# A change to a kernel

A Trainium2 kernel in raw Bass. Each change is traced through the code before it is run; then its result is given, and at the end why.

## The inputs

From the reference program:

~~~python
D_MODEL = 1024
BATCH = 1
SEQ = 256
DEPTH = 2
MOBA_HEADS = 8
HEAD_DIM = D_MODEL // MOBA_HEADS
ROT_DIM = HEAD_DIM // 4
ROPE_THETA = 500000.0
MOBA_BLOCK = 256
MOBA_TOPK = 3
MOBA_Q_CHUNK = 32
DSA_HEADS = 8
DSA_KV_HEADS = 2
DSA_TOPK_MAX = 256
DSA_Q_CHUNK = 128
IDX_HEADS = 8
IDX_DIM = 64
IDX_ROT_DIM = IDX_DIM // 4
D_FF = -(-8 * D_MODEL // (3 * 256)) * 256
MOBA_W = MOBA_HEADS * HEAD_DIM
DSA_QW = DSA_HEADS * HEAD_DIM
DSA_KVW = DSA_KV_HEADS * HEAD_DIM
IDX_QW = IDX_HEADS * IDX_DIM
IN_SIZES = (MOBA_W, MOBA_W, MOBA_W, DSA_QW, DSA_KVW, DSA_KVW, IDX_QW, IDX_DIM, IDX_HEADS, D_MODEL, D_MODEL)
N_IN = 3 * MOBA_W + DSA_QW + 2 * DSA_KVW + IDX_QW + IDX_DIM + IDX_HEADS + 2 * D_MODEL
N_MOD = 6
NORM_EPS = 1e-6
NEG_INF = -1e30
kernel_name = "hybrid_moba_dsa_gated_block"
_drawn_inputs = setup_inputs
def setup_inputs(seed: int = 0) -> dict:
    key = jax.random.key(seed)
    ks = jax.random.split(key, 16)
    f32 = jnp.float32
    x = jax.random.normal(ks[0], (BATCH, SEQ, D_MODEL), f32)
    c = jax.random.normal(ks[1], (BATCH, D_MODEL), f32)
    offset = jax.random.randint(ks[2], (BATCH, 1), 0, 4096, dtype=jnp.int32)
    positions = (offset + jnp.arange(SEQ, dtype=jnp.int32)[None, :]).astype(jnp.int32)
    def nrm(k, shape, fan_in):
        return jax.random.normal(k, shape, f32) * (fan_in ** -0.5)
    def gain(k):
        return 1.0 + 0.05 * jax.random.normal(k, (DEPTH, D_MODEL), f32)
    return {
        "x": x,
        "c": c,
        "positions": positions,
        "w_ada": nrm(ks[3], (DEPTH, D_MODEL, N_MOD * D_MODEL), D_MODEL),
        "b_ada": 0.01 * jax.random.normal(ks[4], (DEPTH, N_MOD * D_MODEL), f32),
        "g_pre_mix": gain(ks[5]),
        "g_post_mix": gain(ks[6]),
        "w_in": nrm(ks[7], (DEPTH, D_MODEL, N_IN), D_MODEL),
        "w_out": nrm(ks[8], (DEPTH, D_MODEL, D_MODEL), D_MODEL),
        "g_pre_ffn": gain(ks[9]),
        "g_post_ffn": gain(ks[10]),
        "w_gate": nrm(ks[11], (DEPTH, D_MODEL, D_FF), D_MODEL),
        "w_up": nrm(ks[12], (DEPTH, D_MODEL, D_FF), D_MODEL),
        "w_down": nrm(ks[13], (DEPTH, D_FF, D_MODEL), D_FF),
    }
def setup_inputs(seed=0):
    import zlib
    import numpy as np
    out = dict(_drawn_inputs(seed))
    spreads = {}
    factors = {}
    for name, (base, spread) in spreads.items():
        noise = np.random.default_rng([zlib.crc32(name.encode()), seed]).standard_normal(out[name].shape)
        drawn = base * np.exp(spread * noise) if base else spread * noise
        out[name] = __import__('jax').numpy.asarray(drawn.astype(out[name].dtype))
    for name, factor in factors.items():
        out[name] = (out[name] * factor).astype(out[name].dtype)
    return out
~~~

## The kernel

This version passes the check below. Parts that the changes do not touch are left out, as marked.

~~~python
from contextlib import ExitStack
import numpy as np
import concourse.bass as bass
from concourse import mybir
P = 128
D = 1024
SEQ = 256
DEPTH = 2
TT = SEQ // P
KT = D // P
DH = 128
HALF = DH // 4 // 2
IH, IDH = 8, 64
IHALF = IDH // 4 // 2
# ... lines 15 to 17 left out
EPS = 1e-6
# ... lines 19 to 23 left out
SMALL = IDH + IH
HALF_QI = IH * IDH // 2
FIRST_COLS = (SMALL + HALF_QI, HALF_QI)
N_CHUNK = 15
# ... lines 28 to 31 left out
OUT_UNIT = 1 + 2 * (N_CHUNK - 1)
FFN_UNIT = OUT_UNIT + KT // 2
UNITS = FFN_UNIT + 3 * N_FF
RAW, RING = 3, 5
PIECE = 1024
# ... lines 37 to 44 stand in the diff
I32 = mybir.dt.int32
ALU = mybir.AluOpType
ACT = mybir.ActivationFunctionType
SH1, SC1, GT1, SH2, SC2, GT2 = range(6)
def up_unit(j):
    return FFN_UNIT + (3 * j - 1 if j else 0)
# ... lines 51 to 59 stand in the diff
    rest, parts = 2 * np.pi, []
    for low in (9, 21, 33, 45):
        part = np.floor(rest * 2.0 ** low) / 2.0 ** low
# ... lines 63 to 65 left out
RSQRT_BITS = float(0x5F3759DF - 2 ** 22 - 2 ** 31)
NEWTON = 3
ROUND = 1.5 * 2.0 ** 23
PI_IN = 3.1415925
SPLITS = {2: [u + RING for u in (0, 1, 2)], 3: [u + RING for u in (3, 4)]} \
# ... lines 71 to 80 left out
        return (2, 3, 3, 2, 3, 2, 3, 2, 2, 2, 0), (4, 8)
    return (1, 1, 1, 1, 1, 1, 1, 1, 0, 0, 0), (9,)
# ... lines 83 to 89 stand in the diff
    (l, mid, of, t) for mid in (True, False) for t in range(TT) for of in ("yx" if mid or l + 1 < DEPTH else "y"))]
OWN_NORMS = [n for n, (l, _, of, t) in enumerate(NORMS) if of == "x"]
POOL_NORMS = [n for n in range(len(NORMS)) if n not in OWN_NORMS]
def last_norm(n):
# ... lines 94 to 100 stand in the diff
        def sem(name):
            return ctx.enter_context(nc.semaphore(name))
        ps = ctx.enter_context(nc.psum_tensor("ps", [P, 8, 512], F32))
        QKT, SCO, PTB, OUT = 4, 5, 6, 7
        sb("to_whole_kilobytes", [P, 224])
        raw = sb("raw", [P, RAW, UNIT])
        w_hi = sb("w_hi", [P, RING, UNIT], F32R)
# ... lines 108 to 110 left out
        t_hi = sb("t_hi", [P, KT, SEQ], F32R)
        t_lo = sb("t_lo", [P, KT, SEQ], F32R)
# ... lines 113 to 120 left out
        junk = hbuf[:, 2, :]
        kiw = sb("kiw", [P, TT, SMALL])
        kid = sb("kid", [P, TT, 2, IDH])
        kiT = sb("kiT", [P, SEQ])
        region = sb("region", [P, 4 * SEQ])
        c_rows = region[:, :]
        qiT = region[:, :].rearrange("p (b n) -> p b n", b=4)
        sx = region[:, 0:3 * P]
# ... lines 129 to 135 stand in the diff
        ffn_s = relu[:, :, 0:256]
        score = sb("score", [P, 3 * P])
        keep = sb("keep", [P, 3 * P])
        ffn_m = sb("ffn_m", [P, TT, 256])
        rope_a, rope_b = ffn_m[:, 0, :], ffn_m[:, 1, :]
        const = sb("const", [P, N_CONST])
        ident = const[:, 0:P]
        causal = const[:, P:4 * P]
        inv_freq = const[:, 4 * P:4 * P + HALF]
        ones = sb("ones", [P, P])
        pos = sb("pos", [P, TT], I32)
        cT = sb("cT", [P, KT])
        cs = sb("cs", [P, KT])
        cols = sb("cols", [P, 3, KT])
        first_scale = sb("first_scale", [P, KT])
        first_shift = sb("first_shift", [P, 2, KT])
        posf = sb("posf", [P, TT])
        ang = sb("ang", [P, 7, TT, HALF])
# ... lines 154 to 160 left out
        ssq = sb("ssq", [P, TT])
        rstd = sb("rstd", [P, TT])
        rms = sb("rms", [P, TT, 2])
# ... lines 164 to 167 left out
        s_const = sem("const_landed")
        s_x = sem("x_landed")
# ... lines 170 to 173 left out
        s_first = [sem(f"first_block_landed{i}") for i in range(FIRST_RING)]
# ... lines 175 to 179 left out
        s_ang = sem("angles")
# ... lines 181 to 183 left out
        s_own_rstd = sem("own_rstd_ready")
        s_cs = sem("silu_c")
        s_sin = sem("sines")
        s_hi = sem("hi_split")
        s_pj = sem("pj_copied")
# ... lines 189 to 194 left out
        s_sq = sem("squares_summed")
# ... lines 196 to 206 left out
        s_adause = sem("ada_used")
# ... lines 208 to 214 stand in the diff
        s_qT = sem("qk_turned")
        s_logit = sem("index_logits")
        s_sco = sem("scores")
        s_prT = sem("prob_turned")
        s_av = sem("head_out")
# ... lines 220 to 230 stand in the diff
        N_MM, N_ROPE, N_QT, N_TURN, N_SPLIT = 2 * N_CHUNK, N_CHUNK, N_CHUNK - 2, 12 + 2 * N_FF, 12 + 2 * N_FF
        first_at = (mixed[:, :, :].rearrange("p t n -> p (t n)"),
# ... lines 233 to 240 stand in the diff
            return {"h1": -4, "mix": 0, "h2": 4, "m": 8}[kind] + i + 1
        def is_head(c):
            return FIRST_HEAD <= c < N_CHUNK
# ... lines 244 to 254 left out
        def inverse_rms(engine, link, t, done):
            u, y, e = rms[:, t, 0:1], rstd[:, t:t + 1], rms[:, t, 1:2]
            link(engine.tensor_scalar(u, ssq[:, t:t + 1], EPS, 0.5, ALU.add, ALU.mult))
            link(engine.tensor_scalar(y.bitcast(I32), u.bitcast(I32), -0.5, RSQRT_BITS, ALU.mult, ALU.add))
            for step in range(NEWTON):
                link(engine.tensor_scalar(e, y, u, y, ALU.mult, ALU.mult))
                ins = engine.tensor_scalar(y, e, 1.5, y, ALU.subtract, ALU.mult)
                if step < NEWTON - 1:
                    link(ins)
            ins.then_inc(done, 1)
        def wait_rstd(eng, n):
            if n in OWN_NORMS:
                eng.wait_ge(s_own_rstd, OWN_NORMS.index(n) + 1)
            else:
                eng.wait_ge(s_rstd, POOL_NORMS.index(n) + 1)
        def wait_multiplied(eng, U):
            l, u = U // UNITS, U % UNITS
            if u in used_units[l]:
                eng.wait_ge(s_used, l * N_USED + used_units[l].index(u) + 1)
            elif u < OUT_UNIT:
                c = [chunk_units(l, c)[-1] for c in range(N_CHUNK)].index(u)
                eng.wait_ge(s_mm, l * N_MM + mm_no(c, 1))
# ... lines 277 to 283 left out
        block = ctx.enter_context(nc.Block())
        @block.sync
        def _(sp):
            pieces = [0]
            def load_unit(l, u):
# ... lines 289 to 291 left out
                if U >= RAW:
                    sp.wait_ge(s_lo, U - RAW + 1)
                n = unit_cols(U // UNITS, U % UNITS)
                sp.dma_start(raw[:, U % RAW, 0:n], w_stream[U // UNITS, U % UNITS, :, 0:n]).then_inc(s_raw[U % RAW], 16)
            def load_pieces(count):
                for _ in range(count):
                    n = pieces[0]
                    l, part = MADE[n // KT]
                    dst, landed, _ = piece_at(n)
                    if n >= ADA_RING:
                        sp.wait_ge(s_adause, n - ADA_RING + 1)
                    k = n % KT
# ... lines 304 to 312 stand in the diff
                    load_unit(0, i)
                    continue
                if i >= FIRST_RING:
                    sp.wait_ge(s_mod, i - FIRST_RING + 1)
                    sp.wait_ge(s_first_sh, i - FIRST_RING + 1)
                sp.dma_start(first_at[i % FIRST_RING], ada_first[i, :, :]).then_inc(s_first[i % FIRST_RING], 16)
# ... lines 319 to 341 left out
            for t in range(TT):
                for i in range(2):
                    sp.wait_ge(s_final, 2 * t + i + 1)
                    sp.dma_start(out[t, :, 512 * i:512 * i + 512],
                                 x[:, t, 512 * i:512 * i + 512]).then_inc(s_out, 16)
            sp.wait_ge(s_out, 2 * 16 * TT)
        @block.gpsimd
        def _(pool):
            links = [0]
            def link(ins):
                ins.then_inc(s_pool, 1)
                links[0] += 1
                pool.wait_ge(s_pool, links[0])
            zeroed = [0]
            def seed(buf, l, part, landed):
# ... lines 357 to 359 left out
                pool.dma_start(buf[0:1, :], b_ada[l:l + 1, part * D:(part + 1) * D]).then_inc(landed, 16)
            def reduce(n, i):
                pool.wait_ge(s_adause, KT * (n + 1))
                nc.gpsimd.partition_all_reduce(acc[:, :], tables[i][:, :], P, bass.bass_isa.ReduceOp.add).then_inc(s_reduced, 1)
# ... lines 364 to 413 left out
            pool.wait_ge(s_mod, KT)
            pool.wait_ge(s_first_sh, KT)
# ... lines 416 to 447 left out
        def _(act):
            def split_hi(l, u):
                U = l * UNITS + u
                if U >= DEPTH * UNITS:
                    return
                n = unit_cols(U // UNITS, U % UNITS)
                act.wait_ge(s_raw[U % RAW], 16 * (U // RAW + 1))
                if U >= RING:
                    wait_multiplied(act, U - RING)
# ... lines 457 to 463 stand in the diff
                    nc.scalar.activation(kiw[:, t, :], src[:, 0:SMALL], ACT.Copy)
                    nc.scalar.activation(pj[:, 1, t, 0:HALF_QI], src[:, SMALL:FIRST_COLS[0]], ACT.Copy).then_inc(s_pj, 1)
                    return
                dst = pj[:, c % 3, t, :]
                if c == 1:
                    nc.scalar.activation(dst[:, HALF_QI:2 * HALF_QI], src[:, 0:HALF_QI], ACT.Copy).then_inc(s_pj, 1)
                    return
                if c == 4:
                    act.wait_ge(s_iT, l * 3 + 3)
                elif c == 5:
                    act.wait_ge(s_qT, l * N_QT + 1)
                elif c > 5:
                    act.wait_ge(s_gated, l * HEADS + last_head(c - 3) + 1)
                if c == 2:
                    nc.scalar.activation(dst[:, 0:256], src[:, 0:256], ACT.Copy)
                    nc.scalar.activation(vb[:, t, :], src[:, 256:512], ACT.Copy).then_inc(s_pj, 1)
                elif not is_pair(c):
                    nc.scalar.activation(dst[:, 0:384], src[:, 0:384], ACT.Copy)
                    nc.scalar.activation(dst[:, 384:512], src[:, 384:512], ACT.Tanh, scale=0.5).then_inc(s_pj, 1)
                else:
                    d = dst.rearrange("p (h a n) -> p h a n", h=2, a=2)
                    q = src.rearrange("p (h a n) -> p h a n", h=2, a=2)
                    nc.scalar.activation(d[:, :, 0, :], q[:, :, 0, :], ACT.Copy)
                    nc.scalar.activation(d[:, :, 1, :], q[:, :, 1, :], ACT.Tanh, scale=0.5).then_inc(s_pj, 1)
# ... lines 488 to 498 left out
            def copy_probT(l, v):
# ... lines 500 to 504 left out
                nc.scalar.activation(probT, ps[:, PTB, 0:3 * P], ACT.Copy).then_inc(s_pT, 1)
            def copy_qkT(l, c):
                act.wait_ge(s_qT, l * N_QT + c - 1)
                if c == 2:
                    nc.scalar.activation(kbT[:, :], ps[:, QKT, :], ACT.Copy).then_inc(s_qkT, 1)
# ... lines 510 to 512 left out
                nc.scalar.activation(qkT[:, :], ps[:, QKT, :], ACT.Copy).then_inc(s_qkT, 1)
            def copy_index(l):
                act.wait_ge(s_iT, l * 3 + 1)
                nc.scalar.activation(kiT[:, :], ps[:, OUT, 0:SEQ], ACT.Copy).then_inc(s_iqk, 1)
                for i, bank in enumerate((QKT, PTB)):
                    act.wait_ge(s_iT, l * 3 + 2 + i)
                    nc.scalar.activation(region[:, 512 * i:512 * i + 512], ps[:, bank, :], ACT.Copy).then_inc(s_iqk, 1)
# ... lines 520 to 526 left out
            def act_hi(l, kind, i, dst, src):
                act.wait_ge(s_turn, l * N_TURN + turn_no(kind, i))
                nc.scalar.activation(dst, src, ACT.Copy).then_inc(s_act_hi, 1)
# ... lines 530 to 540 left out
            def sum_squares(n):
                l, mid, of, t = NORMS[n]
                count = 4 * l + (0 if mid else 2) + t + 1
                if of == "y":
                    act.wait_ge(s_y, count)
                elif l < 0:
                    act.wait_ge(s_x, 16)
                else:
                    act.wait_ge(s_xup, count)
                if n > 1:
                    wait_rstd(act, last_norm(n))
                if n:
                    act.wait_ge(s_sq, n)
                src = x[:, t, :] if of == "x" else ps[:, 2 * t:2 * t + 2, :].rearrange("p b n -> p (b n)")
                dst = junk if l >= 0 else ps[:, 0:2, :].rearrange("p b n -> p (b n)")
                nc.scalar.activation(dst, src, ACT.Square, scale=float(D) ** -0.5,
                                     accum_out=ssq[:, t:t + 1]).then_inc(s_sq, 1)
            def border(l, mid):
                to, kind = (l, "h2") if mid else (l + 1, "h1")
                own = [n for n, norm in enumerate(NORMS) if norm[:2] == (l, mid)]
                for n in own:
                    if l >= 0 and NORMS[n][2:] == ("x", 1):
                        h_hi(to, kind, 0)
                    sum_squares(n)
# ... lines 565 to 586 stand in the diff
                        split_hi(l, u)
                copy_chunk(l, 1, 0)
# ... lines 589 to 602 stand in the diff
                    if s in (3, 4):
# ... lines 604 to 606 left out
                    elif s - 1 < N_CHUNK:
# ... lines 608 to 610 left out
                    if s < N_CHUNK:
                        split_hi(l, SPLITS[s][-1])
                    if s >= N_CHUNK - 1:
                        mix_hi(l, s - N_CHUNK + 1)
                    if is_pair(s - 2):
                        softmax_exp(l, vhead(s - 2, 1))
                    if s >= N_CHUNK:
# ... lines 618 to 624 stand in the diff
                    ahead, behind = up_splits(j)
                    for u in ahead[:1]:
                        split_hi(l, u)
                    if j == 1:
                        m_hi_split(l, 0, 1)
                    for t in range(TT):
# ... lines 631 to 637 left out
                        nc.scalar.activation(ffn_s[:, t, :], ps[:, QKT + t, 0:256], ACT.Silu).then_inc(s_silu, 1)
# ... lines 639 to 645 left out
        def _(dve):
            links = [0]
            def link(ins):
                ins.then_inc(s_dve, 1)
                links[0] += 1
                dve.wait_ge(s_dve, links[0])
            def split_lo(l, u):
                U = l * UNITS + u
                if U >= DEPTH * UNITS:
                    return
                n = unit_cols(U // UNITS, U % UNITS)
                dve.wait_ge(s_hi, U + 1)
                nc.vector.tensor_tensor(w_lo[:, U % RING, 0:n], raw[:, U % RAW, 0:n],
                                        w_hi[:, U % RING, 0:n].bitcast(F32), ALU.subtract).then_inc(s_lo, 1)
            pieces = [0]
            def add_pieces(many):
                for _ in range(many):
# ... lines 663 to 667 left out
                    src, landed, count = piece_at(m)
                    dve.wait_ge(landed, count)
                    if m:
                        dve.wait_ge(s_adause, m)
# ... lines 672 to 677 stand in the diff
                if k:
                    dve.wait_ge(s_first_sh, k)
# ... lines 680 to 693 stand in the diff
                                        ALU.subtract).then_inc(s_first_lo, 1)
            def make_table(n):
                table, extra = ((gate_t, 0.0), (scale_t, 1.0))[(n - 1) % 2]
                dve.wait_ge(s_gain, 16 * n)
                nc.vector.scalar_tensor_tensor(out=table[:, :], in0=acc[:, :], scalar=extra, in1=table[:, :],
                                               op0=ALU.add, op1=ALU.mult).then_inc(s_table, 1)
            def rotate(src, dst, heads, width, cos, sin, done):
# ... lines 701 to 703 left out
                for t in range(TT):
# ... lines 705 to 707 left out
                    ins = nc.vector.tensor_tensor(b[:, t], src[:, t], sn, ALU.mult)
                link(ins)
                for t in range(TT):
# ... lines 711 to 715 left out
                    ins = nc.vector.tensor_tensor(x2, a1[:, :, half:], b1[:, :, 0:half], ALU.add)
                ins.then_inc(s_roped, 1)
                dve.wait_ge(s_roped, done)
            def rope(l, c):
                done = l * N_ROPE + c + 1
                if c == 0 and l == 0:
                    dve.wait_ge(s_rope_t, 1)
                dve.wait_ge(s_pj, l * N_MM + (3 if c == 0 else 2 * c + 2))
                if c == 0:
# ... lines 725 to 727 left out
                    src = kiw[:, :, 0:2 * IHALF].rearrange("p t (h w) -> p t h w", h=1)
# ... lines 729 to 752 left out
            def gate_head(l, c, b):
# ... lines 754 to 761 left out
                cols = slice(h * DH, (h + 1) * DH)
                for t in range(TT):
                    dst = gtmp[:, t, :] if merge else mixed[:, t, cols]
                    ins = nc.vector.scalar_tensor_tensor(out=dst, in0=ps[:, OUT, t * P:(t + 1) * P],
                                                         scalar=rinv[:, t:t + 1], in1=gates[:, t, :],
                                                         op0=ALU.mult, op1=ALU.mult)
                if merge:
                    link(ins)
                    ins = nc.vector.tensor_tensor(mixed[:, :, cols], mixed[:, :, cols], gtmp, ALU.add)
                ins.then_inc(s_gated, 1)
                dve.wait_ge(s_gated, l * HEADS + v + 1)
            def add_index(l, i):
                dve.wait_ge(s_relu, 4 * l + i + 1)
                for b in range(2):
                    for t, cols in enumerate((slice(0, P), slice(P, 3 * P))):
                        first = i == 0 and b == 0
                        ins = nc.vector.scalar_tensor_tensor(
# ... lines 779 to 811 left out
            def normed(l, mid, t):
                n = NORMS.index((l, mid, "x", t))
                if n in OWN_NORMS:
                    dve.wait_ge(s_sq, n + 1)
                    inverse_rms(nc.vector, link, t, s_own_rstd)
                wait_rstd(dve, n)
                dve.wait_ge(s_dve, made[t])
                for i in range(2):
                    cols = slice(512 * i, 512 * i + 512)
                    shift = shift_t[:, cols]
                    nc.vector.scalar_tensor_tensor(out=hbuf[:, t, cols], in0=hbuf[:, t, cols],
                                                   scalar=rstd[:, t:t + 1], in1=shift,
                                                   op0=ALU.mult, op1=ALU.add).then_inc(s_h, 1)
            def gated(l, mid, t):
                dve.wait_ge(s_sq, NORMS.index((l, mid, "y", t)) + 1)
                nc.vector.tensor_tensor(hbuf[:, t, :], ps[:, 2 * t:2 * t + 2, :].rearrange("p b n -> p (b n)"),
                                        gate_t[:, :], ALU.mult).then_inc(s_dve, 1)
                links[0] += 1
                made[t] = links[0]
            def added(l, mid, t):
                wait_rstd(dve, NORMS.index((l, mid, "y", t)))
                dve.wait_ge(s_dve, made[t])
                if not mid and l + 1 == DEPTH:
                    for i in range(2):
                        cols = slice(512 * i, 512 * i + 512)
                        nc.vector.scalar_tensor_tensor(out=x[:, t, cols], in0=hbuf[:, t, cols], scalar=rstd[:, t:t + 1],
                                                       in1=x[:, t, cols], op0=ALU.mult, op1=ALU.add).then_inc(s_final, 1)
                    return
                nc.vector.scalar_tensor_tensor(out=x[:, t, :], in0=hbuf[:, t, :], scalar=rstd[:, t:t + 1],
                                               in1=x[:, t, :], op0=ALU.mult, op1=ALU.add).then_inc(s_xup, 1)
                dve.wait_ge(s_xup, 4 * l + (0 if mid else 2) + t + 1)
            made = [0, 0]
            def border(l, mid):
                to, kind = (l, "h2") if mid else (l + 1, "h1")
                more = to < DEPTH
                gated(l, mid, 0)
                added(l, mid, 0)
                if more:
                    dve.wait_ge(s_table, 4 * l + (2 if mid else 4))
                    scaled(0)
                    dve.wait_ge(s_shift, 2 * l + (1 if mid else 2))
                    normed(l, mid, 0)
                gated(l, mid, 1)
                if more:
                    h_lo(to, kind, 0)
                added(l, mid, 1)
                if more:
                    scaled(1)
                    normed(l, mid, 1)
# ... lines 861 to 887 stand in the diff
                        split_lo(l, u)
                    add_pieces(sum(MIX_PIECES[1]))
                for s in range(2, N_CHUNK + 1):
# ... lines 891 to 894 left out
                    if s - 1 < N_CHUNK:
                        rope(l, s - 1)
                    if s in (3, 4):
# ... lines 898 to 904 stand in the diff
                    if s in TOP_STEPS:
# ... lines 906 to 935 left out
                for j in range(N_FF):
# ... lines 937 to 943 left out
                    for t in range(TT):
# ... lines 945 to 950 left out
                        nc.vector.tensor_tensor(ffn_m[:, t, :], ffn_s[:, t, :], ps[:, QKT + t, 256:512],
                                                ALU.mult).then_inc(s_m, 1)
# ... lines 953 to 963 left out
        def _(pe):
            def product(dst, hi, lo, w_h, w_l, first, last):
                nc.tensor.matmul(dst, hi, w_h, start=first, stop=False)
                nc.tensor.matmul(dst, hi, w_l, start=False, stop=False)
                return nc.tensor.matmul(dst, lo, w_h, start=False, stop=last)
            def project(l, c, t, between=None):
                units = chunk_units(l, c)
                cols = FIRST_COLS[c] if c < 2 else 512
                bank = (c % 2) + 2 * t
                if c < 2:
                    pe.wait_ge(s_xup, 4 * l - 1 + t)
                elif c == 2:
                    pe.wait_ge(s_pj, l * N_MM + 1 + 2 * t)
                else:
                    pe.wait_ge(s_pj, l * N_MM + mm_no(c - 2, t))
                per = KT // len(units)
                for k in range(KT):
                    if c == 0 and k % 4 == 0:
                        pe.wait_ge(s_act_lo, l * N_SPLIT + turn_no("h1", 2 * t + k // 4))
                    U = l * UNITS + units[k // per]
                    if t == 0 and k % per == 0:
                        pe.wait_ge(s_lo, U + 1)
                    a = (k % per) * cols
                    ins = product(ps[:, bank, 0:cols], t_hi[:, k, t * P:(t + 1) * P], t_lo[:, k, t * P:(t + 1) * P],
                                  w_hi[:, U % RING, a:a + cols], w_lo[:, U % RING, a:a + cols], k == 0, k == KT - 1)
                    if t == 1 and k == per - 1 < KT - 1:
                        ins.then_inc(s_used, 1)
                    if between and k == KT // 2 - 1:
                        between()
                ins.then_inc(s_mm, 1)
# ... lines 994 to 1008 left out
            def turn(dst, blocks, signal):
                for i, blk in enumerate(blocks):
                    ins = nc.tensor.transpose(dst[:, i * P:(i + 1) * P], blk, ident)
                ins.then_inc(signal, 1)
            def turn_h(l, kind, t):
                for i in range(2):
                    pe.wait_ge(s_h, 8 * l - (4 if kind == "h1" else 0) + 2 * t + i + 1)
                    if t:
                        pe.wait_ge(s_act_lo, l * N_SPLIT + turn_no(kind, i))
# ... lines 1018 to 1025 stand in the diff
                                          for j in range(2) for t in range(TT)], s_iT)
            def turn_qk(l, c):
                pe.wait_ge(s_roped, l * N_ROPE + c + 1)
                if c == 2:
                    pe.wait_ge(s_iqk, 3 * l + 2)
                else:
                    pe.wait_ge(s_qkT, l * N_QT + c - 2)
                step = 2 if is_pair(c) else 1
                turn(ps[:, QKT, :], [pj[:, c % 3, t, step * j * P:(step * j + 1) * P]
                                     for j in range(2) for t in range(TT)], s_qT)
            def index_logits(l, i):
# ... lines 1037 to 1044 stand in the diff
                        ins = nc.tensor.matmul(ps[:, bank, t * P:(2 * t + 1) * P],
                                               qiT[rows, i, t * P:(t + 1) * P], kiT[rows, 0:(t + 1) * P],
                                               start=True, stop=True)
                ins.then_inc(s_logit, 1)
            def scores(l, c, b):
# ... lines 1050 to 1061 left out
                nc.tensor.matmul(ps[:, SCO, P:3 * P], q[:, P:SEQ], k, start=True, stop=True).then_inc(s_sco, 1)
# ... lines 1063 to 1081 left out
                nc.tensor.matmul(ps[:, OUT, P:2 * P], probT[:, 2 * P:3 * P], val[:, 1, :],
                                 start=False, stop=True).then_inc(s_av, 1)
# ... lines 1084 to 1103 stand in the diff
                if k == 0:
                    pe.wait_ge(s_xn, TT)
# ... lines 1106 to 1153 stand in the diff
                    pe.wait_ge(s_qkT, l * N_QT + N_QT - 1 + i)
                if i:
                    pe.wait_ge(s_act_lo, l * N_SPLIT + turn_no("mix", i - 1))
                turn(ps[:, QKT, :],
                     [mixed[:, t, (2 * i + k) * P:(2 * i + k + 1) * P] for k in range(2) for t in range(TT)], s_turn)
            def out_unit(l, i, t, between=None):
                pe.wait_ge(s_act_lo, l * N_SPLIT + turn_no("mix", i))
                if i == 0:
                    pe.wait_ge(s_pj, l * N_MM + mm_no(N_CHUNK - 1, t))
# ... lines 1163 to 1190 left out
            for l in range(DEPTH):
                if l:
                    fill(SCO, t_hi[:, 0, 0:P], t_hi[:, 0:2, :], 2 * SEQ, FFN_FILL)
                    turn_h(l, "h1", 0)
                    fill(SCO, m_hi[:, 0, 0, 0:P], m_hi[:, 0, :, :], 2 * SEQ, TURN_FILL)
                    project(l, 0, 0)
# ... lines 1197 to 1212 stand in the diff
                    if s == 2:
                        turn_index(l)
                    elif s - 1 < N_CHUNK:
                        turn_qk(l, s - 1)
# ... lines 1217 to 1260 left out
                        down_chunk(l, j - 1, 1)
# ... lines 1262 to 1268 stand in the diff
    w_in, w_out, w_gate, w_up, w_down = map(f, (w_in, w_out, w_gate, w_up, w_down))
    sizes = (D, D, D, D, KV_HEADS * DH, KV_HEADS * DH, IH * IDH, IDH, IH, D, D)
    qa, ka, va, qb, kb, vb, qi, ki, wi, ga, gb, end = np.concatenate([[0], np.cumsum(sizes)])
    head = lambda base, h: list(range(base + h * DH, base + (h + 1) * DH))
    chunks = [list(range(ki, wi + IH)) + list(range(qi, qi + HALF_QI)), list(range(qi + HALF_QI, qi + 2 * HALF_QI)),
              list(range(kb, kb + 512))]
    chunks += [head(qb, h) + head(gb, h) + head(qb, h + 1) + head(gb, h + 1) if dsa
# ... lines 1276 to 1296 left out
    ada_first = np.concatenate([
        part(w_ada, SC1).reshape(KT, P, KT, P).transpose(2, 1, 0, 3).reshape(KT, P, D),
        part(w_ada, SH1).reshape(D, KT, P).transpose(1, 2, 0)], axis=2)
    const = np.zeros((P, N_CONST), np.float32)
    const[:, 0:P] = np.eye(P)
    past = np.arange(P)[None, :] <= np.arange(P)[:, None]
    const[:, P:2 * P] = np.where(past, 0.0, NEG)
    const[:, 3 * P:4 * P] = np.where(past, 0.0, NEG)
    const[:, 4 * P:] = (THETA ** (-np.arange(HALF) / HALF)).astype(np.float32)
    return {
        "x_in": f(x).reshape(TT, P, D).transpose(1, 0, 2),
# ... lines 1308 to 1313 stand in the diff
        "b_ada": f(b_ada),
        "gains": np.stack([f(g_pre_mix), f(g_post_mix), f(g_pre_ffn), f(g_post_ffn)]),
        "w_stream": stream,
# ... lines 1317 to 1327 left out
~~~

## The check

Each version is built for the chip and then run in the instruction-level simulator with its race detector on. The run must end, and the outputs must be finite and agree with the reference within bounds. A version can fail by a data race, a semaphore race, a deadlock, NaN or inf, wrong values, a read of memory that it has not written, or a refusal by the build. The simulator fills memory that was never written with NaN and refuses most reads of bytes that still belong to an earlier tile. The race detector takes semaphore waits and drains, with what follows from them, as order. Queue order serves between TensorE's matmuls and transposes, except in the row-tile case below; on another engine it does not order a compute instruction's write after an earlier compute instruction's read, whatever the distance. It also counts as data races, when nothing orders them, two engines on one PSUM bank and 32-partition quadrant, reads included; two matmuls from different row tiles of one tiling mode into one bank and quadrant; and two Pool instructions in which different Q7 cores both read or both write the same 16 partitions, the cores being counted from each operand's start partition. A wait on an engine's compute instruction covers its earlier compute instructions. Most reads of SBUF or PSUM bytes last written under another tensor's name are refused, padding included.

## Change 1, to the kernel above

~~~diff
--- before.py
+++ after.py
@@ -37,8 +37,8 @@
 PARTS = 6
 ADA_RING = 2
 FIRST_RING = 3
-FIRST_ORDER = ((0, False), (0, True), (1, False), (1, True), (2, False), (2, True), (3, False), (3, True),
-               (4, False), (4, True), (5, False), (6, False), (7, False))
+FIRST_ORDER = ((0, False), (0, True), (1, False), (1, True), (2, False), (3, False), (2, True), (4, False),
+               (5, False), (6, False), (3, True), (7, False), (4, True))
 N_CONST = P + 3 * P + HALF
 F32 = mybir.dt.float32
 F32R = mybir.dt.float32r
@@ -51,9 +51,9 @@
 def down_unit(j):
     return FFN_UNIT + (3 * j + 4 if j < N_FF - 1 else 3 * j + 2)
 def chunk_units(l, c):
-    if c > 2:
+    if c > 1:
         return [2 * c - 1, 2 * c]
-    return ([0, 3], [1], [2, 4])[c] if l == 0 else ([0, 1], [2], [3, 4])[c]
+    return ([0, 2], [1])[c] if l == 0 else ([0, 1], [2])[c]
 def unit_cols(l, u):
     return KT // 2 * FIRST_COLS[0] if u in chunk_units(l, 0) else UNIT
 def two_pi_parts():
@@ -83,7 +83,8 @@
 def up_splits(j):
     ahead = [OUT_UNIT + 2 + RING, OUT_UNIT + 3 + RING] if j == 0 else [down_unit(j - 2) + RING] if j > 1 else []
     return ahead, [up_unit(j) + RING, up_unit(j) + 1 + RING]
-FIRST_FILL = (16, 10, 10, 8)
+FIRST_SPLIT = (0, 1, 3, 6)
+FIRST_FILL = (30, 4, 4)
 MIXER_FILL, FFN_FILL, TURN_FILL = 16, 23, 4
 TURN_AT = 7
 NORMS = [(-1, False, "x", t) for t in range(TT)] + [n for l in range(DEPTH) for n in (
@@ -94,7 +95,7 @@
     return max((m for m in range(n) if NORMS[m][3] == NORMS[n][3]), default=None)
 ATTENDED = [(dsa, h + b) for dsa, h in HEAD_CHUNKS for b in range(1 + dsa)]
 HEADS = len(ATTENDED)
-def hybrid_decoder_trunk(nc, x_in, c_in, pos_in, const_in, cols_in, ada_first, w_ada, b_ada, gains, w_stream, out):
+def hybrid_decoder_trunk(nc, x_in, c_in, pos_in, const_in, c_row, cols_in, ada_first, w_ada, b_ada, gains, w_stream, out):
     with ExitStack() as ctx:
         def sb(name, shape, dt=F32):
             return ctx.enter_context(nc.sbuf_tensor(name, shape, dt))
@@ -129,7 +130,6 @@
         prob = region[:, 3 * P:6 * P]
         qkT = sb("qkT", [P, 512])
         kbT = sb("kbT", [P, 512])
-        wide_c = (qkT, kbT)
         vb = sb("vb", [P, TT, 256])
         relu = sb("relu", [P, 2, 3 * P])
         probT = relu[:, 0, :]
@@ -208,7 +208,6 @@
         s_table = sem("table_made")
         s_dve = sem("dve_chain")
         s_ones = sem("ones_set")
-        s_wide = sem("wide_c_made")
         s_mm = sem("projected")
         s_used = sem("unit_used")
         s_iT = sem("index_turned")
@@ -220,11 +219,12 @@
         s_turn = sem("act_turned")
         s_y = sem("sublayer_out")
         s_up = sem("up_projected")
-        s_c_wide = sem("c_spread")
-        s_c_rows = sem("c_rows_copied")
+        s_c_row = sem("c_row_landed")
+        s_c_rows = sem("silu_c_rows")
         s_mod = sem("first_scale_summed_and_x_turned")
         s_xn = sem("x_normed")
         s_first_sh = sem("first_shift_summed")
+        s_first_cols = sem("first_scale_and_shift_ready")
         s_first_h = sem("first_h_made")
         s_first_hi = sem("first_hi_split")
         s_first_lo = sem("first_lo_split")
@@ -233,8 +233,6 @@
                     wide_t[:, 0:2, :].rearrange("p t n -> p (t n)"), wide_t[:, 2:4, :].rearrange("p t n -> p (t n)"))
         def piece_at(n):
             return ada[:, n % ADA_RING, :], s_ada[n % ADA_RING], 16 * (n // ADA_RING + 1)
-        def first_bank(c, t):
-            return 4 + t if c == 2 else c + 2 * t
         def mm_no(c, t):
             return 2 * t + c + 1 if c < 2 else 2 * c + t + 1
         def turn_no(kind, i):
@@ -304,9 +302,10 @@
                     sp.dma_start(dst, w_ada[l, k * P:(k + 1) * P, part * D:(part + 1) * D]).then_inc(landed, 16)
                     pieces[0] += 1
             sp.dma_start(cT[:], c_in).then_inc(s_c, 16)
+            sp.dma_start(x[:, :, :], x_in).then_inc(s_x, 16)
+            sp.dma_start(c_rows, c_row.broadcast_to([P, D])).then_inc(s_c_row, 16)
             sp.dma_start(const[:], const_in).then_inc(s_const, 16)
             sp.dma_start(pos[:], pos_in).then_inc(s_const, 16)
-            sp.dma_start(x[:, :, :], x_in).then_inc(s_x, 16)
             sp.dma_start(cols[:, :, :], cols_in).then_inc(s_cols, 16)
             for i, is_unit in FIRST_ORDER:
                 if is_unit:
@@ -457,7 +456,7 @@
                 nc.scalar.activation(w_hi[:, U % RING, 0:n], raw[:, U % RAW, 0:n], ACT.Copy).then_inc(s_hi, 1)
             def copy_chunk(l, c, t):
                 act.wait_ge(s_mm, l * N_MM + mm_no(c, t))
-                src = ps[:, first_bank(c, t) if l == 0 and c < 3 else (c % 2) + 2 * t, :]
+                src = ps[:, (c % 2) + 2 * t, :]
                 if c < 2 and l:
                     act.wait_ge(s_turn, l * N_TURN + turn_no("h1", 3))
                 if c == 0:
@@ -565,22 +564,27 @@
                 if l >= 0 and to < DEPTH:
                     h_hi(to, kind, 1)
             def first_hi(k):
+                act.wait_ge(s_first_cols, k + 1)
+                if k > 1:
+                    act.wait_ge(s_first_lo, k - 1)
+                nc.scalar.activation(ffn_m[:, k % 2, :], ps[:, QKT + k % 4, 0:SEQ], ACT.Identity,
+                                     bias=first_shift[:, 1, k:k + 1], scale=first_scale[:, k:k + 1]).then_inc(s_first_h, 1)
                 act.wait_ge(s_first_h, k + 1)
                 nc.scalar.activation(t_hi[:, k, :], ffn_m[:, k % 2, :], ACT.Copy).then_inc(s_first_hi, 1)
             act.wait_ge(s_c, 16)
             nc.scalar.activation(cs[:, :], cT[:, :], ACT.Silu).then_inc(s_cs, 1)
-            act.wait_ge(s_c_wide, 1)
-            nc.scalar.activation(c_rows, ps[:, PTB:PTB + 2, :].rearrange("p b n -> p (b n)"), ACT.Copy).then_inc(s_c_rows, 1)
-            border(-1, False)
+            sum_squares(0)
+            act.wait_ge(s_c_row, 16)
+            nc.scalar.activation(c_rows, c_rows, ACT.Silu).then_inc(s_c_rows, 1)
             for k in range(KT):
-                if k in (0, 2, 3, 4, 5):
-                    split_hi(0, (0, 2, 3, 4, 5).index(k))
+                if k in FIRST_SPLIT:
+                    split_hi(0, FIRST_SPLIT.index(k))
+                if k == KT // 2:
+                    act.wait_ge(s_ang, 1)
+                    nc.scalar.activation(ang[:, 4:6], ang[:, 2:4], ACT.Sin).then_inc(s_sin, 1)
                 first_hi(k)
-            act.wait_ge(s_ang, 1)
-            nc.scalar.activation(ang[:, 4:6], ang[:, 2:4], ACT.Sin).then_inc(s_sin, 1)
+            split_hi(0, RING - 1)
             for l in range(DEPTH):
-                if l == 0:
-                    split_hi(l, RING)
                 copy_chunk(l, 0, 0)
                 if l:
                     for u in range(RAW, RING):
@@ -589,14 +593,11 @@
                 for s in range(2, N_CHUNK + 3):
                     if s == 2:
                         copy_chunk(l, 0, 1)
-                    if s - 1 < N_CHUNK and (l or s != 3):
+                    if s - 1 < N_CHUNK:
                         copy_chunk(l, s - 1, 1)
-                    if s == 2 and l == 0:
-                        copy_chunk(l, 2, 0)
-                        copy_chunk(l, 2, 1)
                     if is_pair(s - 3):
                         copy_probT(l, vhead(s - 3, 1))
-                    for u in SPLITS[s][1 if s == 2 and l == 0 else 0:-1]:
+                    for u in SPLITS[s][:-1]:
                         split_hi(l, u)
                     if is_head(s - 2):
                         softmax_exp(l, vhead(s - 2))
@@ -618,7 +619,7 @@
                         split_hi(l, SPLITS[s][-1])
                     if s in (3, 4):
                         rectify(l, 2 * (s - 3) + 1)
-                    if s < N_CHUNK and (l or s > 2):
+                    if s < N_CHUNK:
                         copy_chunk(l, s, 0)
                 border(l, True)
                 for j in range(N_FF):
@@ -672,6 +673,29 @@
                     nc.vector.scalar_tensor_tensor(out=buf[:, :], in0=src, scalar=cs[:, k:k + 1],
                                                    in1=buf[:, :], op0=ALU.mult, op1=ALU.add).then_inc(s_adause, 1)
                     pieces[0] += 1
+            def first_rms():
+                tiles = [(rms[:, t, 0:1], rstd[:, t:t + 1], rms[:, t, 1:2], ssq[:, t:t + 1]) for t in range(TT)]
+                done = [0, 0]
+                def linked(t, ins):
+                    ins.then_inc(s_dve, 1)
+                    links[0] += 1
+                    done[t] = links[0]
+                for t, (u, y, e, sq) in enumerate(tiles):
+                    linked(t, nc.vector.tensor_scalar(u, sq, EPS, 0.5, ALU.add, ALU.mult))
+                for t, (u, y, e, sq) in enumerate(tiles):
+                    dve.wait_ge(s_dve, done[t])
+                    linked(t, nc.vector.tensor_scalar(y.bitcast(I32), u.bitcast(I32), -0.5, RSQRT_BITS, ALU.mult, ALU.add))
+                for step in range(NEWTON):
+                    for t, (u, y, e, sq) in enumerate(tiles):
+                        dve.wait_ge(s_dve, done[t])
+                        linked(t, nc.vector.tensor_scalar(e, y, u, y, ALU.mult, ALU.mult))
+                    for t, (u, y, e, sq) in enumerate(tiles):
+                        dve.wait_ge(s_dve, done[t])
+                        ins = nc.vector.tensor_scalar(y, e, 1.5, y, ALU.subtract, ALU.mult)
+                        if step < NEWTON - 1:
+                            linked(t, ins)
+                        else:
+                            ins.then_inc(s_own_rstd, 1)
             def first_h(k):
                 block = first_at[k % FIRST_RING]
                 dve.wait_ge(s_first[k % FIRST_RING], 16 * (k // FIRST_RING + 1))
@@ -680,14 +704,11 @@
                 nc.vector.tensor_tensor_reduce(junk, block[:, D:], c_rows, 1.0, 0.0, ALU.mult, ALU.add,
                                                first_shift[:, 0, k:k + 1]).then_inc(s_first_sh, 1)
                 dve.wait_ge(s_mod, k + 1)
-                bank = PTB + k % 2
-                nc.vector.tensor_scalar(first_scale[:, k:k + 1], ps[:, bank, SEQ:SEQ + 1], cols[:, 1, k:k + 1],
+                nc.vector.tensor_scalar(first_scale[:, k:k + 1], ps[:, QKT + k % 4, SEQ:SEQ + 1], cols[:, 1, k:k + 1],
                                         cols[:, 0, k:k + 1], ALU.add, ALU.mult)
                 dve.wait_ge(s_first_sh, k + 1)
-                link(nc.vector.tensor_tensor(first_shift[:, 1, k:k + 1], first_shift[:, 0, k:k + 1], cols[:, 2, k:k + 1],
-                                             ALU.add))
-                nc.vector.tensor_scalar(ffn_m[:, k % 2, :], ps[:, bank, 0:SEQ], first_scale[:, k:k + 1],
-                                        first_shift[:, 1, k:k + 1], ALU.mult, ALU.add).then_inc(s_first_h, 1)
+                nc.vector.tensor_tensor(first_shift[:, 1, k:k + 1], first_shift[:, 0, k:k + 1], cols[:, 2, k:k + 1],
+                                        ALU.add).then_inc(s_first_cols, 1)
             def first_lo(k):
                 dve.wait_ge(s_first_hi, k + 1)
                 nc.vector.tensor_tensor(t_lo[:, k, :], ffn_m[:, k % 2, :], t_hi[:, k, :].bitcast(F32),
@@ -861,27 +882,23 @@
                     h_lo(to, kind, 1)
             nc.vector.memset(ones[:, :], 1.0).then_inc(s_ones, 1)
             dve.wait_ge(s_ones, 1)
-            dve.wait_ge(s_cs, 1)
-            for k in range(KT):
-                ins = nc.vector.tensor_scalar(wide_c[k // 4][:, (k % 4) * P:(k % 4 + 1) * P], ones[:, :],
-                                              cs[:, k:k + 1], None, ALU.mult)
-            ins.then_inc(s_wide, 1)
+            dve.wait_ge(s_x, 16)
+            nc.vector.tensor_tensor_reduce(junk, x[:, 1, :], x[:, 1, :], 1.0 / D, 0.0, ALU.mult, ALU.add,
+                                           ssq[:, 1:2]).then_inc(s_sq, 1)
             dve.wait_ge(s_cols, 16)
             link(nc.vector.tensor_scalar(cols[:, 1, :], cols[:, 1, :], 1.0, None, ALU.add))
+            dve.wait_ge(s_sq, TT)
+            first_rms()
             for t in range(TT):
-                dve.wait_ge(s_sq, t + 1)
-                inverse_rms(nc.vector, link, t, s_own_rstd)
                 wait_rstd(dve, t)
                 nc.vector.tensor_scalar(hbuf[:, t, :], x[:, t, :], rstd[:, t:t + 1], None, ALU.mult).then_inc(s_xn, 1)
             dve.wait_ge(s_c_rows, 1)
             for k in range(KT):
                 first_h(k)
-                if k == 0:
-                    split_lo(0, 0)
+                if k in FIRST_SPLIT:
+                    split_lo(0, FIRST_SPLIT.index(k))
                 first_lo(k)
-                if k in (1, 2, 3, 4):
-                    split_lo(0, k)
-            split_lo(0, RING)
+            split_lo(0, RING - 1)
             for l in range(DEPTH):
                 if l:
                     for u in range(RAW, RING):
@@ -898,7 +915,7 @@
                         add_index(l, 2 * (s - 3))
                     if is_head(s - 3):
                         gate_head(l, s - 3, 0)
-                    for u in SPLITS[s][1 if s == 2 and l == 0 else 0:-1]:
+                    for u in SPLITS[s][:-1]:
                         split_lo(l, u)
                     if s in MIX_PIECES:
                         add_pieces(MIX_PIECES[s][0])
@@ -1018,8 +1035,6 @@
                     turn(ps[:, PTB + i, :], [hbuf[:, t, (4 * i + k) * P:(4 * i + k + 1) * P] for k in range(4)], s_turn)
             def turn_index(l):
                 pe.wait_ge(s_roped, l * N_ROPE + 2)
-                if l == 0:
-                    pe.wait_ge(s_pj, mm_no(2, 0))
                 turn(ps[:, OUT, :], [kid[:, t, :, :].rearrange("p a n -> p (a n)") for t in range(TT)], s_iT)
                 for i, bank in enumerate((QKT, PTB)):
                     turn(ps[:, bank, :], [pj[:, 1, t, (2 * i + j) * P:(2 * i + j + 1) * P]
@@ -1037,8 +1052,6 @@
                 pe.wait_ge(s_iqk, 3 * l + 3)
                 if i:
                     pe.wait_ge(s_relu, 4 * l + i)
-                elif l == 0:
-                    pe.wait_ge(s_pj, mm_no(2, 1))
                 for b, bank in enumerate((SCO, OUT)):
                     rows = slice(IDH * b, IDH * (b + 1))
                     for t in range(TT):
@@ -1084,20 +1097,11 @@
             def fill(bank, stationary, moving, cols, count):
                 for _ in range(count):
                     nc.tensor.matmul(ps[:, bank, 0:cols], stationary, moving, start=True, stop=True)
-            def spread_c():
-                pe.wait_ge(s_wide, 1)
-                pe.wait_ge(s_const, 32)
-                for k in range(KT):
-                    ins = nc.tensor.matmul(ps[:, PTB + k // 4, (k % 4) * P:(k % 4 + 1) * P],
-                                           wide_c[k // 4][:, (k % 4) * P:(k % 4 + 1) * P], ident, start=True, stop=True)
-                ins.then_inc(s_c_wide, 1)
             def first_block(k):
-                block, bank = first_at[k % FIRST_RING], PTB + k % 2
+                block, bank = first_at[k % FIRST_RING], QKT + k % 4
                 pe.wait_ge(s_first[k % FIRST_RING], 16 * (k // FIRST_RING + 1))
-                if k > 1:
-                    pe.wait_ge(s_first_h, k - 1)
-                elif k == 0:
-                    pe.wait_ge(s_c_rows, 1)
+                if k > 3:
+                    pe.wait_ge(s_first_h, k - 3)
                 for i in range(KT):
                     nc.tensor.matmul(ps[:, bank, SEQ:SEQ + 1], block[:, i * P:(i + 1) * P], cs[:, i:i + 1],
                                      start=i == 0, stop=i == KT - 1)
@@ -1106,48 +1110,40 @@
                 turn(ps[:, bank, :], [hbuf[:, t, k * P:(k + 1) * P] for t in range(TT)], s_mod)
             def first_product(c, t, k):
                 units = chunk_units(0, c)
-                cols = FIRST_COLS[c] if c < 2 else 512
+                cols = FIRST_COLS[c]
                 per = KT // len(units)
                 u = units[k // per]
                 pe.wait_ge(s_lo, u + 1)
                 pe.wait_ge(s_first_lo, k + 1)
                 a = (k % per) * cols
-                ins = product(ps[:, first_bank(c, t), 0:cols], t_hi[:, k, t * P:(t + 1) * P], t_lo[:, k, t * P:(t + 1) * P],
+                ins = product(ps[:, c + 2 * t, 0:cols], t_hi[:, k, t * P:(t + 1) * P], t_lo[:, k, t * P:(t + 1) * P],
                               w_hi[:, u % RING, a:a + cols], w_lo[:, u % RING, a:a + cols], k == 0, k == KT - 1)
                 if k == KT - 1:
                     ins.then_inc(s_mm, 1)
                 elif t == 1 and k == per - 1:
                     ins.then_inc(s_used, 1)
-            def first_products(ks, chunks):
-                for k in ks:
-                    for these in ((0, 1), (2,)):
-                        for t in range(TT):
-                            for c in these:
-                                if c in chunks:
-                                    first_product(c, t, k)
+            def first_products(k, chunks):
+                for t in range(TT):
+                    for c in chunks:
+                        first_product(c, t, k)
             def first_phase():
-                spread_c()
-                fill(2, ones[:, :], ones[:, :], P, FIRST_FILL[0])
+                pe.wait_ge(s_ones, 1)
+                fill(0, ones[:, :], ones[:, :], P, FIRST_FILL[0])
+                pe.wait_ge(s_cs, 1)
+                pe.wait_ge(s_const, 32)
                 first_block(0)
-                fill(5, ones[:, :], ones[:, :], P, FIRST_FILL[1])
+                fill(1, ones[:, :], ones[:, :], P, FIRST_FILL[1])
                 first_block(1)
-                first_products((0,), (0,))
-                fill(5, ones[:, :], ones[:, :], P, FIRST_FILL[2])
+                fill(1, ones[:, :], ones[:, :], P, FIRST_FILL[2])
+                first_products(0, (0,))
                 first_block(2)
-                first_products((1,), (0,))
-                first_products((0, 1), (1,))
-                fill(5, ones[:, :], ones[:, :], P, FIRST_FILL[3])
-                first_block(3)
-                first_products((2,), (0, 1))
-                first_products((0, 1, 2), (2,))
-                first_block(4)
-                first_products((3,), (0, 1, 2))
-                first_block(5)
-                first_products((4,), (0, 1, 2))
-                first_block(6)
-                first_products((5,), (0, 1, 2))
-                first_block(7)
-                first_products((6, 7), (0, 1, 2))
+                first_products(1, (0,))
+                first_products(0, (1,))
+                first_products(1, (1,))
+                for k in range(3, KT):
+                    first_block(k)
+                    first_products(k - 1, (0, 1))
+                first_products(KT - 1, (0, 1))
             def turn_mixed(l, i):
                 pe.wait_ge(s_gated, l * HEADS + 1 + max(v for v, (_, h) in enumerate(ATTENDED) if h // 2 == i))
                 if i < 2:
@@ -1197,16 +1193,8 @@
                     project(l, 1, 0, lambda: turn_h(l, "h1", 1))
                     project(l, 0, 1)
                     project(l, 1, 1)
-                else:
-                    project(l, 3, 0)
-                    turn_index(l)
-                    project(l, 3, 1, lambda: index_logits(l, 0))
-                    turn_qk(l, 2)
-                    index_logits(l, 1)
-                for s in range(2 if l else 4, N_CHUNK + 2):
-                    if l == 0 and s == 4:
-                        project(l, s, 0, lambda: index_logits(l, 2))
-                    elif s < N_CHUNK:
+                for s in range(2, N_CHUNK + 2):
+                    if s < N_CHUNK:
                         project(l, s, 0)
                     else:
                         out_unit(l, s - N_CHUNK, 0)
@@ -1262,7 +1250,7 @@
                 down_chunk(l, N_FF - 1, 0)
                 for j in (N_FF - 2, N_FF - 1):
                     down_chunk(l, j, 1)
-_INS = ("x_in", "c_in", "pos_in", "const_in", "cols_in", "ada_first", "w_ada", "b_ada", "gains", "w_stream")
+_INS = ("x_in", "c_in", "pos_in", "const_in", "c_row", "cols_in", "ada_first", "w_ada", "b_ada", "gains", "w_stream")
 def laid_out(x, c, positions, w_ada, b_ada, g_pre_mix, g_post_mix, w_in, w_out, g_pre_ffn, g_post_ffn,
              w_gate, w_up, w_down):
     f = lambda a: np.asarray(a)
@@ -1308,6 +1296,7 @@
         "c_in": f(c).reshape(KT, P).T,
         "pos_in": f(positions).reshape(TT, P).T,
         "const_in": const,
+        "c_row": np.ascontiguousarray(f(c)).reshape(1, D),
         "cols_in": np.stack([column(f(g_pre_mix)[0]), column(part(b_ada, SC1)), column(part(b_ada, SH1))], axis=1),
         "ada_first": ada_first,
         "w_ada": f(w_ada),
~~~

### Trace

1. The hunks in order.
 - FIRST_ORDER: DMA order of first blocks and weight units 0 to 4.
 - `chunk_units`: layer 0 becomes [0, 2], [1], and chunk 2 takes [3, 4].
 - FIRST_SPLIT and FIRST_FILL = (30, 4, 4) are new constants.
 - Signature, `_INS` and `laid_out`: new input `c_row`, [1, D].
 - `wide_c`, `s_wide`, `s_c_wide` go; `s_c_row` and `s_first_cols` arrive.
 - `first_bank` goes.
 - SP: x DMA earlier, broadcast DMA into `c_rows`.
 - `copy_chunk`: banks (c%2)+2t.
 - ACT: `first_hi` now makes `ffn_m` from PSUM bank QKT+k%4; `sum_squares(0)` alone; SiLU in place on `c_rows`; the Sin moves to k == 4; splits at FIRST_SPLIT.
 - DVE: `first_rms`, a reduce of x tile 1 into `ssq`, `first_h` reading QKT+k%4, `spread_c` input removed.
 - PE: `spread_c` removed, fills into banks 0 and 1, first blocks over banks 4 to 7, products for chunks 0 and 1 only, and layer 0 enters the common loop at s = 2.

2. DMA order and ring. Unit U waits `s_lo >= U-RAW+1`: unit 3 needs 1, unit 4 needs 2. Block i waits `s_mod` and `s_first_sh` at i-2: block 3 needs 1, block 6 needs 4. Unit 3 comes after block 6 in the queue. `split_lo(0, 0)` runs at k = 0 and `split_lo(0, 1)` at k = 1, so units 3 and 4 have their release early. Unit 2 is loaded after block 3 and split at k = 3; chunk 0 first uses it in `first_product(0, t, 4)`, after `s_lo >= 3`. Unit 1 is used by `first_products(0, (1,))` after `s_lo >= 2`, given at k = 1. No cycle is formed here.

3. Bank reuse in the first phase. Block k writes bank 4+k%4. For k = 4 the wait is `s_first_h >= 1`, which ACT gives after reading bank 4 for k = 0. The DVE read of column SEQ precedes `s_first_cols`, on which ACT waits, so it too lies before `s_first_h`. For k = 7 the wait is 4, covering k = 3 in bank 7. DVE and ACT never share a bank unordered: DVE waits `s_mod >= k+1`, ACT waits `s_first_cols >= k+1`. This closes.

4. Slots of `ffn_m`. ACT writes slot k%2; for k = 2 it waits `s_first_lo >= 1`, the DVE read of k = 0; for k = 7 it waits 6, the read of k = 5. Its own copy into `t_hi` for k-2 lies before that DVE read through `s_first_hi`. The read-back `act.wait_ge(s_first_h, k + 1)` orders the write and the copy. Closed.

5. `c_rows`. DMA writes all 128 rows, ACT waits `s_c_row >= 16`, and DVE waits `s_c_rows >= 1`. That wait also covers the earlier `cs` write on ACT, so removing `dve.wait_ge(s_cs, 1)` leaves no hole; PE gets its own `s_cs` wait before `first_block(0)`.

6. `first_rms`. Does `s_sq` with two incrementing engines admit an ambiguous wait? ACT adds one, DVE adds one, and the next wait is `s_sq >= TT` = 2, which needs both. Each chain step waits `done[t]`; tile 0's last write gives `s_own_rstd` 1 and tile 1's gives 2. The `junk` write of the tile-1 reduce is ended by the same `s_sq` wait before `first_h` writes `junk` again. Closed.

7. What does `sum_squares(0)` write as its elementwise output? NORMS[0] is (-1, False, "x", 0), so l = -1, and the line `dst = junk if l >= 0 else ps[:, 0:2, :]...` selects PSUM banks 0 and 1, all 128 partitions, 512 columns each. This function is not in the diff. Its waits for n = 0 are only `act.wait_ge(s_x, 16)`; `if n > 1` and `if n` are both skipped. Before it ACT has waited only on `s_c`. So this ACT write depends only on two DMAs.

8. What does PE write to those banks at that point? `first_phase` begins `pe.wait_ge(s_ones, 1)`, then `fill(0, ones[:, :], ones[:, :], P, FIRST_FILL[0])`: 30 matmuls into `ps[:, 0, 0:128]`, all partitions. `s_ones` comes from the DVE memset, DVE's first printed instruction, with nothing of ACT behind it. The PE waits that could reach ACT, `s_cs` and later `s_xn`, are after this fill.

9. Is there an order the other way, fill before the Square? ACT would need a wait that rests, directly or through another engine, on an increment that PE makes at or after the end of the fill. `fill` increments nothing, and the first PE signal is `s_mod` from `first_block(0)`, which itself needs `s_xn >= TT`, hence `s_sq >= 2`, hence the Square. ACT's printed lines from `act.wait_ge(s_c, 16)` to `sum_squares(0)` are adjacent in the hunk and hold no PE wait. Thus the fill and the Square are unordered in both directions.

10. Did the earlier code avoid this? There the first fill went to bank 2, outside banks 0 and 1, and later ones to bank 5. The new bank number moves the fill onto the Square's output. The Trainium skill's PSUM page says two engines on one bank and quadrant at the same time collide, a TensorE write with a ScalarE write included; here even the bytes overlap, columns 0 to 127 of bank 0. That neither result is read does not remove the conflict.

11. The fills into bank 1: `fill(1, ...)` follows `first_block(0)`, whose `pe.wait_ge(s_xn, TT)` stands after `s_own_rstd` and `s_sq >= 2`. Those are ordered after the Square. Only the first fill is exposed.

12. Remaining places, briefly. Layer 0 at s = 2 now follows the common path: `project(0, 2, 0)` waits `s_pj >= 1`, and `turn_index` waits `s_roped >= 2`, after DVE has passed ACT's chunk copies that come behind all `first_hi` reads of banks 4 to 7. The ACT wait on `s_ang` before k = 4 depends on a producer whose lines are left out, so its place relative to `s_mod >= KT` cannot be decided.

13. Ranking: the bank 0 conflict between the 30 warm-up matmuls and the ACT Square is unordered on every schedule and comes at the very start. Everything else traced closes, apart from the unseen `s_ang` producer. The forecast is a data race on PSUM bank 0.

Verdict before the run: it fails with a data race (chance of passing: 4 in 100).

### Result

The version failed with a data race.

~~~text
PsumBankConflict: PSUM bank conflict (core 0): Activation WRITE(ps) and the earlier PE WRITE(ps) both use PSUM bank 0, partitions 0-31, and nothing orders them: the earlier instruction is PE instruction #20 and engine Activation is only synchronized with PE instructions through #0.
Prior Instruction I-4185 :  PE Matmult out=[dt.float32@ps_set:[[4096, 128], [1, 128]]] in=[dt.float32@ones_set:[[128, 128], [1, 128]], dt.float32@ones_set:[[128, 128], [1, 128]]] start_tensor_calc=True stop_tensor_calc=True tile_size=(128, 128) tile_position=(0, 0) 
Current Instruction I-793 : ACT Activation wait:S[x_landed]>=16 out=[dt.float32@ps_set:[[4096, 128], [1, 1024]], dt.float32@ssq_set:[[2, 128], [1, 1]]] in=[dt.float32@x_set:[[2048, 128], [1, 1024]], 0, 0.03125, 0] func=ActivationFunctionType.Square  update:S[squares_summed]++1
~~~

## Trying a fix

Steps 7 to 9 found it: Activation I-793, the Square waiting only on `x_landed`, and PE #20, from the 30 matmuls of `fill(0, ...)`, both write bank 0 unordered. The warm-up needs a bank outside 0 and 1; bank 2 keeps its early start.

~~~diff
--- before.py
+++ after.py
@@ -1129,5 +1129,5 @@
             def first_phase():
                 pe.wait_ge(s_ones, 1)
-                fill(0, ones[:, :], ones[:, :], P, FIRST_FILL[0])
+                fill(2, ones[:, :], ones[:, :], P, FIRST_FILL[0])
                 pe.wait_ge(s_cs, 1)
                 pe.wait_ge(s_const, 32)
~~~

Bank 2 has no ACT or DVE access until `copy_chunk` for chunk 0, t = 1, which waits on `s_mm`; the product there comes later in the PE queue and starts with `start=True`. The bank 1 fills already follow `s_xn`. The patch adds no wait or count. What remains is a fault this one hid, chiefly the left-out producer of `s_ang` or the left-out list `used_units`; passing remains the likelier outcome. Chance of passing: 85 in 100.

The patched version passed the check.

The run confirms that the move of the first fill to bank 2 removes the race, and that nothing else in change 1 fails the check; the patched version was not run on a chip. It is a cure: it adds no wait, keeps all 30 matmuls and their start after `s_ones`, and takes back nothing of change 1 but the bank number of that one fill. The code shows no other fill to mend.

## Why change 1 failed

The check forbids two engines on one PSUM bank and quadrant with nothing ordering them, and the Trainium skill's PSUM page gives the matching rule for the chip: guard PSUM with semaphores by bank and quadrant. Before the change the same Square was safe because the fills used banks 2 and 5.

The chip is exposed as well: the page measures a TensorE write against a ScalarE write as `PSUM_COLLISION`, status 1004, when they overlap in time, though the squares themselves go unread. Whether they overlap there was not run.

The trace in hindsight. Steps 7 to 9 hold and decide the case. Step 1 lists FIRST_FILL among the new constants, though the diff only changes its value from (16, 10, 10, 8); the forecast does not rest on that. Recounted and right: first-block waits of 1 at k = 4 and 4 at k = 7, the `s_first_lo` wait of 6 at k = 7, and raw-slot waits of 1 and 2 for units 3 and 4. Step 11 cleared the bank 1 fills by the `s_xn` wait; the patched version leaves them in bank 1 and passes. Step 12 left the `s_ang` producer open because its lines are left out; the patched version keeps that ACT wait and passes, so the doubt is settled for the simulator.

To carry over. When matmuls, warm-up ones included, move to another PSUM bank, or the waits before them are removed, list every other engine's access to the same bank and 32-partition quadrants, reads and throwaway elementwise outputs of accumulating activations included, and find the order that waits or drains give each pair.
